# A change to a kernel

A Trainium2 kernel in raw Bass. Each change is traced through the code before it is run; then its result is given, and at the end why.

## The inputs

From the reference program:

~~~python
D_MODEL = 1024
BATCH = 1
SEQ = 256
DEPTH = 2
CHUNK = 64
Q_BLOCK = 128
PLE_DIM = 256
D_FF = 2816
CONV_DIM = 512
CONV_GROUPS = 8
CONV_K = 3
N_HEADS = 8
NOPE_DIM = 128
ROPE_DIM = 64
V_DIM = 128
Q_LORA = 384
KV_LORA = 256
ROPE_THETA = 10000.0
EPS = 1e-6
QK_DIM = NOPE_DIM + ROPE_DIM
ATTN_SCALE = QK_DIM ** -0.5
IN_SPLITS = (CONV_DIM, CONV_DIM, CONV_DIM, Q_LORA, KV_LORA, ROPE_DIM, D_MODEL, D_MODEL)
IN_COLS = sum(IN_SPLITS)
GLA_HEADS = 4
GLA_DK = D_MODEL // 2 // GLA_HEADS
GLA_DV = D_MODEL // GLA_HEADS
GLA_GATE_RANK = 16
GLA_TAU = 16.0
GLA_CHUNK = 64
NSA_HEADS = 16
NSA_GROUPS = 4
NSA_HPG = NSA_HEADS // NSA_GROUPS
NSA_HEAD_DIM = D_MODEL // NSA_HEADS
CMP_BLOCK = 32
CMP_STRIDE = 16
CMP_HIDDEN = 256
SLC_BLOCK = 64
SLC_TOP_N = 16
WINDOW = 512
ROPE_THETA_2 = 500000.0
ROT_DIM = NSA_HEAD_DIM // 4
N_EXPERTS = 16
N_EXPERT_GROUPS = 4
EXPERTS_PER_GROUP = N_EXPERTS // N_EXPERT_GROUPS
TOP_K = 2
D_FF_EXPERT = D_MODEL // 4
DN_ALPHA = (2 * DEPTH) ** 0.25
def setup_inputs(seed=0):
    out = dict(first_inputs(seed))
    for name, value in second_inputs(seed + 1).items():
        if name != "x":
            out[name + "_2"] = value
    return out
def setup_inputs(seed=0):
    import zlib
    import numpy as np
    out = dict(_drawn_inputs(seed))
    spreads = {}
    factors = {'nsa_cmp_pe_2': 2.721}
    for name, (base, spread) in spreads.items():
        noise = np.random.default_rng([zlib.crc32(name.encode()), seed]).standard_normal(out[name].shape)
        drawn = base * np.exp(spread * noise) if base else spread * noise
        out[name] = __import__('jax').numpy.asarray(drawn.astype(out[name].dtype))
    for name, factor in factors.items():
        out[name] = (out[name] * factor).astype(out[name].dtype)
    return out
~~~

## The kernel

This version passes the check below. Parts that the changes do not touch are left out, as marked.

~~~python
import math
from contextlib import ExitStack, contextmanager
import numpy as np
import concourse.bass as bass
from concourse import mybir
F32 = mybir.dt.float32
F32R = mybir.dt.float32r
BF16 = mybir.dt.bfloat16
I32 = mybir.dt.int32
ALU = mybir.AluOpType
ACT = mybir.ActivationFunctionType
AX = mybir.AxisListType
P = 128
# ... lines 14 to 16 left out
KD = D // P
# ... lines 18 to 25 left out
GH, GDK, GDV, GRANK, GTAU = 4, 128, 256, 16, 16.0
NHEADS, NG, HPG, DH = 16, 4, 4, 64
# ... lines 28 to 41 left out
MOE_UNITS = 3 * NE
NSA_UNITS = 18
# ... lines 44 to 117 left out
    seen = end[None, None, :] <= pos[:, :, None]
# ... lines 119 to 139 left out
def feed_forward_units(gate, up, down):
    out = []
    for i in range(gate.shape[1] // SIDE):
        s = slice(i * SIDE, (i + 1) * SIDE)
        out += [unit(gate[:, s]), unit(up[:, s])]
        if i:
            out.append(unit(down[(i - 1) * SIDE:i * SIDE]))
    return out + [unit(down[-SIDE:])]
def weight_stream(a):
    units = []
# ... lines 150 to 179 left out
    nk, nv = GH * GDK, GH * GDV
    q, k, v, _, r = np.split(w, np.cumsum([nk, nk, nv, GRANK]), axis=1)
# ... lines 182 to 228 left out
class Seen:
    def __init__(self, who, per_trip):
        self.who, self.per_trip, self.count, self.loops = who, per_trip, {}, []
    def more(self, sem, n=1, tag=""):
        key = sem.name + tag
        self.count[key] = self.count.get(key, 0) + n
        return self.at(sem, tag)
# ... lines 236 to 244 left out
    def loop(self, engine, label, trips):
        before = dict(self.count)
        with engine.Fori(0, trips) as trip:
            self.loops.append((label, trip))
            yield trip
            self.loops.pop()
        for key, n in self.count.items():
# ... lines 252 to 254 left out
def two_blocks(nc, per_trip, stream, consts, masks, smalls, x_in, p_in, pos_in, out):
    n_units = stream.shape[0]
    with ExitStack() as ctx:
# ... lines 258 to 266 left out
        x_hi = sb("x_hi", [P, KD, T], F32R)
        x_lo = sb("x_lo", [P, KD, T], F32R)
        rstd = sb("rstd", [P, T])
        rstd_low = sb("rstd_low", [P, 2, T])
        side = sb("side", [P, 2, T])
# ... lines 272 to 287 left out
        psa = ctx.enter_context(nc.psum_tensor("psa", [P, 4, 512], F32))
        psd = ctx.enter_context(nc.psum_tensor("psd", [P, 4, 512], F32))
        raws = [raw[:, s, :] for s in range(SLOTS)] + [x32[:].rearrange("p k t -> p (k t)")]
        raws += [raw_y[:, s, :] for s in range(2)]
        def psa_of(bank):
            return psa[:, bank, :]
        def psd_of(bank):
            return psd[:, bank, :]
# ... lines 296 to 314 left out
        def by_block(part, kind):
            flat = part[:].rearrange("p k t -> p (k t)")
# ... lines 317 to 328 left out
        g_conv = view(4108, KD, T)
        g_mla = view(6156, KD, T)
# ... lines 331 to 336 left out
        probs1 = view(14860, 3, 384)
# ... lines 338 to 340 left out
        merged = x32
        rope_a, rope_b = side, act_gate
        probs_t1 = [t[:].rearrange("p a t -> p (a t)")[:, 0:384] for t in (side, act_gate)]
# ... lines 344 to 369 left out
        x_flat = [t[:].rearrange("p k t -> p (k t)") for t in (x_hi, x_lo)]
# ... lines 371 to 421 left out
        unit_done = sem("unit_done")
        evac = sem("evac")
# ... lines 424 to 438 left out
        x_ready = sem("x_ready")
# ... lines 440 to 446 left out
        o_done = sem("o_done")
# ... lines 448 to 458 left out
        dve_step = sem("dve_step")
# ... lines 460 to 485 left out
        def pair(bank):
            return psa[:, bank, :].rearrange("p (a t) -> p a t", a=2)
# ... lines 488 to 493 left out
        def four(half, acc=psa):
            return acc[:, 2 * half:2 * half + 2, :].rearrange("p a (b t) -> p (a b) t", b=2)
        @block.sync
        def _(sp):
# ... lines 498 to 508 left out
            def experts(at):
                order = moe_raws(ring[0] % SLOTS)
                fetched = seen.at(lo_done)
                for u, (n, part) in enumerate(MOE_ORDER):
                    r = order[u]
                    earlier = [v for v in range(u) if order[v] == r]
                    if n == NE and part == 0:
# ... lines 516 to 525 left out
                    source = at + 3 * n + part if n < NE else group * (3 * EG) + (at + 3 * (n - NE) + part)
# ... lines 527 to 533 left out
            dense = n_units - 2 * MOE_UNITS - NSA_UNITS
            with seen.loop(sp, "units", dense // SLOTS) as i:
                for j in range(SLOTS):
                    fetch(i * SLOTS + j)
            for j in range(dense // SLOTS * SLOTS, dense):
                fetch(j)
            experts(dense)
            for j in range(NSA_UNITS):
                fetch(dense + MOE_UNITS + j)
            seen.more(turned, 4)
            experts(dense + MOE_UNITS + NSA_UNITS)
# ... lines 545 to 550 left out
        def _(pool):
# ... lines 552 to 579 left out
            for i in range(KD):
                pool.wait_ge(parts_ready, i + 1)
                parts = nsa_parts[:, i % 2].rearrange("p (x b d) -> p x b d", b=2, d=DH)
                pool.tensor_tensor(nsa_sum[:, i % 2].rearrange("p (x d) -> p x d", d=DH), parts[:, :, 0, :],
                                   parts[:, :, 1, :], ALU.add).then_inc(summed, 1)
        @block.scalar
        def _(act):
            seen = Seen("act", per_trip)
            seen.more(unit_done, SLOTS, "result")
            ring = [0]
            def step(ins):
                ins.then_inc(act_step, 1)
                act.wait_ge(act_step, seen.more(act_step))
            moe_ring = []
            def split_hi():
                s = ring[0] % SLOTS
                ring[0] += 1
                if moe_ring:
                    r = moe_ring.pop(0)
                    act.wait_ge(raw_full[r], seen.more(raw_full[r], 16))
                    act.wait_ge(unit_done, seen.more(unit_done, tag="slot"))
# ... lines 601 to 603 left out
                act.wait_ge(unit_done, seen.more(unit_done, tag="slot"))
# ... lines 605 to 619 left out
            def pieces_behind(piece):
# ... lines 621 to 625 left out
                seen.more(unit_done, 4, "result")
# ... lines 627 to 630 left out
            def inverse_root(mean_square, features=D, eps=EPS):
# ... lines 632 to 634 left out
                act.activation(rstd[:], rstd[:], ACT.Exp, scale=-0.5).then_inc(rstd_ready, 1)
            def token_norm(i, z, banks, split=False):
# ... lines 637 to 639 left out
                act.activation(tok_rstd, tok_rstd, ACT.Exp, scale=-0.5).then_inc(tok_rstd_ready, 1)
# ... lines 641 to 655 left out
                def high(j):
                    lo, hi = PIECES[j]
                    act.activation(x_hi[:, lo:hi, :], h[:, lo:hi, :], ACT.Copy).then_inc(xh_ready, 1)
# ... lines 659 to 667 left out
            def units(n, after=None):
                for j in range(n):
                    split_hi()
                    done = seen.more(unit_done, tag="result")
                    if after is not None:
                        act.wait_ge(unit_done, done)
                        after(j)
            def feed_forward(label, trips, hid_to=y_hi):
                def trip(first):
# ... lines 677 to 681 left out
                    seen.more(unit_done, tag="result")
                    act.activation(act_gate[:], act_gate[:], ACT.Silu).then_inc(silu_done, 1)
                    split_hi()
                    seen.more(unit_done, tag="result")
                    if not first:
                        split_hi()
                        act.wait_ge(unit_done, seen.more(unit_done, tag="result"))
                    act.wait_ge(side_ready, seen.more(side_ready))
                    act.activation(hid_to[:, 0:2, :], side[:], ACT.Copy).then_inc(hid_hi, 1)
# ... lines 691 to 694 left out
                seen.more(unit_done, tag="result")
            def moe(last):
# ... lines 697 to 701 left out
                def slots(k, part):
                    act.wait_ge(gathered, seen.more(gathered))
                    bs = gather_blocks[part]
                    act.activation(slots_x[:, bs, 0, k, :],
                                   gather_banks[(2 * k + part) % 6][:, 0:P * (bs.stop - bs.start)].rearrange(
                                       "p (b s) -> p b s", s=P), ACT.Copy).then_inc(slots_hi, 1)
                def silu(n):
                    two = n < 2 or (n > EG and n % EG == 1)
                    act.wait_ge(unit_done, seen.more(unit_done, 2 if two else 3, "result"))
# ... lines 711 to 715 left out
                def out_hi(b):
                    for half in range(2):
                        if half == 0:
                            act.wait_ge(moe_out, seen.more(moe_out))
                        else:
                            act.wait_ge(unit_done, seen.more(unit_done, 1 if b < EG else 2, "result"))
# ... lines 722 to 732 left out
                for k in range(KD):
                    for part in range(2):
                        slots(k, part)
# ... lines 736 to 753 left out
            def attention(items, scale, probs, probs_t):
                act.preload_act_table(ACT.Exp)
                for t in range(items + 4):
                    if 0 <= t - 2 < items:
                        act.wait_ge(t_done, seen.more(t_done))
                        act.activation(probs_t[t % 2], psd[:, t % 2, 0:384], ACT.Copy).then_inc(pt_ready, 1)
                    if t < items:
                        act.wait_ge(nmax_ready, seen.more(nmax_ready))
                        b = 8 * (t % 4)
                        act.activation(probs[:, t % 3, 0:P], psa[:, t % 4, 0:P], ACT.Exp,
                                       bias=stats[:, b + 2:b + 3], scale=scale, accum_out=stats[:, b + 4:b + 5])
                        act.activation(probs[:, t % 3, P:384], psa[:, t % 4, P:384], ACT.Exp,
                                       bias=stats[:, b + 3:b + 4], scale=scale,
                                       accum_out=stats[:, b + 5:b + 6]).then_inc(exp_done, 1)
                    if 0 <= t - 4:
                        i = t - 4
                        act.wait_ge(pv_done, seen.more(pv_done))
                        act.activation(y_hi[:, i, :], psd[:, 2 + i % 2, 0:T], ACT.Copy).then_inc(xh_ready, 1)
            operand(gain_in, x_hi)
            split_hi()
            split_hi()
            squares()
            with seen.loop(act, "layers", DEPTH) as l:
                feed_forward("ffn1", FF_TRIPS)
                operand(gain("mix"), x_hi)
# ... lines 779 to 793 left out
                act.activation(rstd_low[:], rstd_low[:], ACT.Exp, scale=-0.5).then_inc(rstd_ready, 1)
# ... lines 795 to 799 left out
                act.activation(g_conv, g_conv, ACT.Sigmoid).then_inc(act_out, 1)
                units(4)
                split_x([(0, 4)], conv_c, x_hi)
                act.wait_ge(for_act, seen.more(for_act))
                act.activation(g_mla, g_mla, ACT.Sigmoid).then_inc(act_out, 1)
                units(1)
# ... lines 806 to 813 stand in the diff
                act.activation(x_hi[:, 6:8, :], p_all[:, bass.ds(l * 2, 2), :], ACT.Copy).then_inc(act_out, 1)
                feed_forward("ffn2", FF_TRIPS, x_hi)
                operand(gain("ple"), y_hi)
                units(2, lambda j: act.activation(g_mla[:, 4 * j:4 * j + 4, :], four(j), ACT.Copy).then_inc(gate_out, 1))
                squares()
                split_hi()
                inverse_root(psd[:, 3, 0:T])
                act.preload_act_table(ACT.Sigmoid)
                for j in range(4):
# ... lines 823 to 825 left out
                    gj = g_conv[:, 2 * j:2 * j + 2, :]
                    act.activation(gj, gj, ACT.Sigmoid).then_inc(gate_out, 1)
                    if j > 0:
                        operand_piece(j - 1, gain_in, x_hi)
                operand_piece(3, gain_in, x_hi)
                seen.more(unit_done, 4, "result")
# ... lines 832 to 838 left out
            step(act.activation(gla_t, gla_t, ACT.Exp, scale=-1.0))
# ... lines 840 to 842 left out
            act.activation(gla_eb, gla_b, ACT.Exp, scale=1.0 / GTAU)
            act.activation(gla_z, gla_b, ACT.Exp, scale=-1.0 / GTAU)
            act.activation(gla_kend, gla_t, ACT.Exp, scale=1.0 / GTAU).then_inc(act_out, 1)
# ... lines 846 to 850 left out
            for i in range(GH):
                act.wait_ge(pe_to_act, seen.more(pe_to_act))
                act.activation(sq8[:, 2 * i:2 * i + 2, :], pair(i), ACT.Square).then_inc(head_squared, 1)
# ... lines 854 to 857 left out
            act.activation(gla_rs, gla_rs, ACT.Exp, scale=-0.5).then_inc(rstd_ready, 1)
# ... lines 859 to 881 left out
            act.preload_act_table(ACT.Exp)
            act.wait_ge(for_act, seen.more(for_act))
            act.activation(nsa_p, nsa_s, ACT.Exp).then_inc(act_out, 1)
            units(1)
            split_hi()
            act.wait_ge(unit_done, seen.more(unit_done, tag="result"))
# ... lines 888 to 890 left out
            ins.then_inc(evac, 1)
            act.wait_ge(pe_to_act, seen.more(pe_to_act))
            act.activation(nsa_pt, four(1, psd), ACT.Copy).then_inc(pt_copied, 1)
            items = 2 * NHEADS
            for t in range(items + 7):
                if 0 <= t - 2 < items:
# ... lines 897 to 900 left out
                if t < items:
# ... lines 902 to 904 left out
                    act.activation(nsa_probs[:, t % 3, 0:P], psa[:, t % 3, 0:P], ACT.Exp,
                                   bias=nsa_top[:, t % 4, 0:1], accum_out=nsa_den[:, i % 2, c:c + 1])
                    act.activation(nsa_probs[:, t % 3, P:384], psa[:, t % 3, P:384], ACT.Exp,
# ... lines 908 to 919 left out
        def _(dve):
            seen = Seen("dve", per_trip)
            seen.more(unit_done, SLOTS, "result")
            ring = [0]
            def step(ins):
                ins.then_inc(dve_step, 1)
                dve.wait_ge(dve_step, seen.more(dve_step))
            def mark(signal):
                dve.drain().then_inc(signal, 1)
            def settle():
                dve.drain()
# ... lines 931 to 942 left out
            def split_x(pieces, src, hi, lo, to=0):
                for a, b in pieces:
                    dve.wait_ge(xh_ready, seen.more(xh_ready))
                    dve.tensor_tensor(lo[:, to + a:to + b, :], src[:, a:b, :], hi[:, to + a:to + b, :],
                                      ALU.subtract).then_inc(x_ready, 1)
            def operand_lo(j, gains, to):
# ... lines 949 to 953 left out
                ins.then_inc(x_ready, 1)
# ... lines 955 to 962 left out
            def moments_of(banks_of_piece, j):
                for tt, bank in banks_of_piece:
                    dve.bn_stats(parts_bn[:, tt, j, :], bank)
            def token_norm(i, z, banks, chunks, split=False):
                settle()
# ... lines 968 to 986 left out
                if split:
                    settle()
                    split_x(PIECES, h, x_hi, x_lo)
            def units(n, after, early=False):
                for j in range(n):
                    late_split = early and j == n - 1
                    if not late_split:
                        split_lo()
                    done = seen.more(unit_done, tag="result")
                    if after is not None:
                        settle()
                        dve.wait_ge(unit_done, done)
                        ins = after(j)
                        if ins is not None:
                            ins.then_inc(evac, 1)
                    if late_split:
                        split_lo()
            def feed_forward(label, trips, hid=(y_hi, y_lo), after=None):
                def trip(first):
                    split_lo()
                    settle()
                    if first:
                        wait_rstd()
                    dve.wait_ge(unit_done, seen.more(unit_done, tag="result"))
                    times_rstd(act_gate[:], pair(0)).then_inc(gate_scaled, 1)
                    split_lo()
                    dve.wait_ge(unit_done, seen.more(unit_done, tag="result"))
                    step(times_rstd(side[:], pair(1)))
                    dve.wait_ge(silu_done, seen.more(silu_done))
                    dve.tensor_tensor(side[:], side[:], act_gate[:], ALU.mult).then_inc(side_ready, 1)
                    if not first:
                        split_lo()
                        seen.more(unit_done, tag="result")
                    dve.wait_ge(hid_hi, seen.more(hid_hi))
                    dve.tensor_tensor(hid[1][:, 0:2, :], side[:], hid[0][:, 0:2, :],
# ... lines 1022 to 1026 left out
                settle()
                for b in range(4):
                    if b < 3:
                        dve.wait_ge(bank_done, seen.more(bank_done))
                    else:
                        dve.wait_ge(unit_done, seen.more(unit_done, tag="result"))
# ... lines 1033 to 1038 left out
            def copy_to(dst, width=2):
                return lambda j: dve.tensor_copy(dst[:, 2 * j:2 * j + width, :], pair(j % 4)[:, 0:width, :])
            def attention(items, scale, probs):
                for t in range(items + 5):
                    if 0 <= t - 5:
                        i = t - 5
                        dve.wait_ge(xh_ready, seen.more(xh_ready))
                        dve.tensor_tensor(y_lo[:, i, :], psd[:, 2 + i % 2, 0:T], y_hi[:, i, :],
                                          ALU.subtract).then_inc(o_done, 1)
                    if t < items:
                        b, s = 8 * (t % 4), t % 4
                        dve.wait_ge(s_done, seen.more(s_done))
                        dve.tensor_reduce(stats[:, b:b + 1], psa[:, s, 0:P], AX.X, ALU.max)
                        step(dve.tensor_reduce(stats[:, b + 1:b + 2], psa[:, s, P:384], AX.X, ALU.max))
                        dve.tensor_scalar(stats[:, b + 2:b + 4], stats[:, b:b + 2], -scale, None,
                                          ALU.mult).then_inc(nmax_ready, 1)
                    if 0 <= t - 1 < items:
                        u = t - 1
                        b = 8 * (u % 4)
                        dve.wait_ge(exp_done, seen.more(exp_done))
                        step(dve.reciprocal(stats[:, b + 6:b + 8], stats[:, b + 4:b + 6]))
                        pu = probs[:, u % 3, :]
                        dve.tensor_scalar(pu[:, 0:P], pu[:, 0:P], stats[:, b + 6:b + 7], None, ALU.mult)
                        dve.tensor_scalar(pu[:, P:384], pu[:, P:384], stats[:, b + 7:b + 8], None,
                                          ALU.mult).then_inc(p_ready, 1)
            dve.memset(zero[:], 0.0).then_inc(for_pe, 1)
            dve.sem_inc(lo_done, 2 * SLOTS)
            dve.sem_inc(unit_done, SLOTS)
            dve.wait_ge(stream_in, 16 * 2)
            dve.tensor_copy(gain_in[:], sml[:, 0:KD]).then_inc(norm_in, 4)
            settle()
            for j in range(4):
                operand_lo(j, gain_in, (x_hi, x_lo))
# ... lines 1072 to 1074 left out
            with seen.loop(dve, "layers", DEPTH) as l:
                settle()
                dve.tensor_copy(cur[:], sml[:, bass.ds(l * LAYER_COLS, LAYER_COLS)])
                dve.tensor_copy(gain_in[:], sml[:, bass.ds(l * LAYER_COLS + LAYER_COLS, KD)])
                feed_forward("ffn1", FF_TRIPS, after=(gain("mix"), (x_hi, x_lo)))
# ... lines 1080 to 1082 left out
                def low(j):
# ... lines 1084 to 1087 left out
                    if j == 3:
                        for to, part in ((second, first), (first, second)):
                            dve.tensor_tensor(k_r[to, 1, :], pair(j)[part, 0, :], rstd[part], ALU.mult)
                    return times_rstd(dst, pair(j)[:, 0:n, :], n)
# ... lines 1092 to 1103 left out
                for part in TURN_PARTS:
                    step(dve.scalar_tensor_tensor(trig_x, trig_n, -part, src, ALU.mult, ALU.add))
# ... lines 1106 to 1109 left out
                units(2, lambda j: times_rstd(conv_c[:, 2 * j:2 * j + 2, :], pair(j)))
                seen.more(sq_ready, 2)
                settle()
# ... lines 1113 to 1118 left out
                def times_c(j):
                    c, z = conv_c[:, 2 * j:2 * j + 2, :], conv_z[:, 2 * j:2 * j + 2, 2:T + 2]
                    step(dve.tensor_tensor(z, pair(2 + j), c, ALU.mult))
                    return times_rstd(z, z)
                units(2, times_c)
                settle()
# ... lines 1125 to 1135 left out
                def times_b(j):
                    c = conv_c[:, 2 * j:2 * j + 2, :]
                    step(dve.tensor_tensor(c, pair(j), c, ALU.mult))
# ... lines 1139 to 1142 left out
                units(4, lambda j: times_rstd(g_conv[:, 2 * j:2 * j + 2, :], pair((2 + j) % 4)))
# ... lines 1144 to 1151 left out
                units(4, lambda j: times_rstd(g_mla[:, 2 * j:2 * j + 2, :], pair((2 + j) % 4)))
                mark(x32_ready)
                mark(for_act)
                split_x([(0, 4)], conv_c, x_hi, x_lo)
                def query(j):
                    c = cos1.unsqueeze(1).broadcast_to([P, 2, T])
                    s = sin1.unsqueeze(1).broadcast_to([P, 2, T])
                    r1, r2 = four(0, psd)[:, 0:2, :], four(0, psd)[:, 2:4, :]
# ... lines 1160 to 1162 left out
                    def combine(to, combined):
                        for e, part in enumerate((first, second)):
                            ins = dve.tensor_tensor(turned_q[to, :, e, :], rope_a[part], rope_b[part], combined)
                        return ins
                    step(combine(first, ALU.subtract))
                    dve.tensor_tensor(rope_a[:], r2, c, ALU.mult)
                    step(dve.tensor_tensor(rope_b[:], r1, s, ALU.mult))
                    return combine(second, ALU.add)
                units(1, query)
# ... lines 1172 to 1183 stand in the diff
                units(4, merge, early=True)
                split_x([PIECES[3]], merged, x_hi, x_lo)
                def residual(j):
                    hj = h[:, 2 * j:2 * j + 2, :]
                    dve.tensor_tensor(hj, hj, pair(j), ALU.add).then_inc(norm_in, 1)
                    if j > 0:
# ... lines 1190 to 1194 left out
                dve.tensor_tensor(x_lo[:, 6:8, :], p_all[:, bass.ds(l * 2, 2), :], x_hi[:, 6:8, :],
                                  ALU.subtract).then_inc(x_ready, 1)
                feed_forward("ffn2", FF_TRIPS, (x_hi, x_lo), after=(gain("ple"), (y_hi, y_lo)))
# ... lines 1198 to 1200 left out
                def add_embedding(j):
                    hj, gj, pj = (t[:, 2 * j:2 * j + 2, :] for t in (h, g_conv, g_mla))
# ... lines 1203 to 1206 left out
                settle()
                wait_rstd()
                for j in range(4):
                    dve.wait_ge(unit_done, seen.more(unit_done, tag="result"))
                    times_rstd(g_conv[:, 2 * j:2 * j + 2, :], pair(j)).then_inc(for_act, 1)
                    if j > 0:
                        add_embedding(j - 1)
                    if j > 1:
                        operand_lo(j - 2, gain_in, (x_hi, x_lo))
# ... lines 1216 to 1218 left out
                operand_lo(2, gain_in, (x_hi, x_lo))
                operand_lo(3, gain_in, (x_hi, x_lo))
                fold_squares()
            split_lo()
            settle()
            wait_rstd()
            dve.wait_ge(unit_done, seen.more(unit_done, tag="result"))
            times_rstd(gla_q[:, 0:2, :], pair(0)).then_inc(evac, 1)
# ... lines 1227 to 1231 left out
            units(1, lambda j: times_rstd(gla_q[:, 2:4, :], pair(1)))
# ... lines 1233 to 1235 left out
            units(1, lambda j: times_rstd(gla_k[:, 0:2, :], pair(2)))
# ... lines 1237 to 1243 left out
            units(1, lambda j: times_rstd(gla_k[:, 2:4, :], pair(3)), early=True)
# ... lines 1245 to 1271 left out
            settle()
# ... lines 1273 to 1285 left out
            def gate_scaled_to(j):
                dst = gla_r[:, 2 * j:2 * j + 2, :]
                times_rstd(dst, pair(j)).then_inc(r_scaled, 1)
# ... lines 1289 to 1304 left out
            for i in range(GH):
                dve.wait_ge(head_squared, i + 1)
                dve.tensor_tensor(x32[:, 2 * i:2 * i + 2, :], pair(i), gla_r[:, 2 * i:2 * i + 2, :],
                                  ALU.mult).then_inc(heads_read, 1)
            settle()
# ... lines 1310 to 1340 left out
            def moe(last):
# ... lines 1342 to 1350 left out
                def slots(k, part):
                    bs = gather_blocks[part]
                    dve.wait_ge(slots_hi, seen.more(slots_hi))
                    dve.tensor_tensor(slots_x[:, bs, 1, k, :],
                                      gather_banks[(2 * k + part) % 6][:, 0:P * (bs.stop - bs.start)].rearrange(
                                          "p (b s) -> p b s", s=P),
                                      slots_x[:, bs, 0, k, :].bitcast(F32), ALU.subtract).then_inc(slots_lo, 1)
                def hidden(n):
                    dve.wait_ge(moe_silu, seen.more(moe_silu))
                    dve.scalar_tensor_tensor(side[:, n % 2, :], act_gate[:, n % 2, :],
# ... lines 1361 to 1407 left out
                for k in range(KD):
                    for part in range(2):
                        slots(k, part)
# ... lines 1411 to 1426 left out
                seen.more(unit_done, 3 * TILES, "result")
# ... lines 1428 to 1433 left out
            def shifted(kind):
                dst = nsa_c32[:, kind].rearrange("p (q s) t -> p q s t", s=2)
                src = pair(kind)
# ... lines 1437 to 1441 left out
            def query_to(j):
                return lambda _: dve.tensor_scalar(nsa_q[:, 2 * j:2 * j + 2, :], pair((2 + j) % 4), DH ** -0.5,
                                                    None, ALU.mult)
            def block_low(a):
                dve.wait_ge(xh_ready, seen.more(xh_ready))
                for i0 in (0, 8):
                    lo, hi = (by_block(part, a)[:, i0:i0 + 8, 0:60].rearrange("p i (c g) -> p i c g", g=NG)
                              for part in (y_lo, y_hi))
                    dve.tensor_tensor(lo, block_tokens(a, i0), hi, ALU.subtract)
                dve.tensor_tensor(by_block(y_lo, a)[:, :, 60:62], pe_both, by_block(y_hi, a)[:, :, 60:62],
                                  ALU.subtract).then_inc(x_ready, 1)
# ... lines 1453 to 1470 left out
            def hidden_rows(kind, bank):
                return lambda _: dve.tensor_copy(nsa_hid_rows[0:CROWS, kind, :], psa[0:CROWS, bank, 0:CHID])
# ... lines 1473 to 1481 left out
            units(1, lambda _: dve.tensor_copy(nsa_k32[:, 0], pair(1)))
# ... lines 1483 to 1495 left out
            units(1, lambda _: dve.tensor_copy(nsa_k32[:, 1], pair(2)))
# ... lines 1497 to 1530 left out
            rope_keys(0, nsa_ks, pair(3))
# ... lines 1532 to 1537 left out
            rope_keys(1, nsa_kw, pair(2))
# ... lines 1539 to 1541 left out
            seen.more(unit_done, tag="result")
            items = 2 * NHEADS
            seen.more(pv_done, DEPTH * NH)
            seen.more(t_done, DEPTH * NH)
            for t in range(items + 8):
                if t >= 11 and (t - 11) % 4 == 0:
                    i = (t - 11) // 4
                    dve.wait_ge(xh_ready, seen.more(xh_ready))
                    dve.tensor_tensor(y_lo[:, i, :], psa[:, 3, 0:T], y_hi[:, i, :], ALU.subtract).then_inc(o_done, 1)
                if t < items:
# ... lines 1552 to 1555 left out
                if 0 <= t - 2 < items:
# ... lines 1557 to 1560 left out
                if t >= 6 and (t - 6) % 4 == 0 and t - 6 < items:
# ... lines 1562 to 1567 left out
                if t >= 7 and (t - 7) % 4 == 0 and t - 7 < items:
                    i = (t - 7) // 4
                    settle()
# ... lines 1571 to 1582 left out
        def _(pe):
# ... lines 1584 to 1586 left out
            pending = []
            def take():
                s = ring[0] % SLOTS
                ring[0] += 1
                pe.wait_ge(lo_done, seen.more(lo_done, 2))
                return s
            def settle(leave=0):
                while len(pending) > leave:
                    signal = pending.pop(0)
                    pe.wait_ge(signal, seen.more(signal))
            def product(out, w, x, first, last, weights_move=False):
                (wh, wl), (xh, xl) = w, x
                for n, (a, b) in enumerate(((wh, xh), (wh, xl), (wl, xh))):
                    lhs, rhs = (b, a) if weights_move else (a, b)
                    ins = pe.matmul(out, lhs, rhs, start=first and n == 0, stop=last and n == 2,
                                    skip_group_check=True)
# ... lines 1603 to 1615 stand in the diff
                ins.then_inc(unit_done, 1)
            def block_of(b, acc=psa):
# ... lines 1618 to 1630 stand in the diff
                for k in range(n):
                    if wait is not None and k % every == 0:
                        pe.wait_ge(wait, seen.more(wait))
                    ins = pe.matmul(out, ones, src[:, k, :], start=k == 0, stop=k == n - 1)
                if signal is not None:
                    ins.then_inc(signal, 1)
            def keep_warm(n, bank):
                for _ in range(n):
                    pe.matmul(bank, zero[:, 0:P], zero[:], start=True, stop=True, skip_group_check=True)
# ... lines 1640 to 1643 left out
            def projected_residual(bank):
                for tt in range(TT):
                    residual(psa[:, bank, tt * T:tt * T + T], tt, (2 * bank, 2 * bank + 1), first=tt == 0)
            def out_projection(first_wait=(), ready=x_ready, late_residual=False):
                for j in range(4):
                    s = take()
                    if j == 3 and late_residual:
                        projected_residual(3)
                    for tt in range(TT):
                        t0 = slice(tt * P, tt * P + P)
                        for k in range(KD):
                            if j == 0 and tt == 0 and k in first_wait:
                                pe.wait_ge(ready, seen.more(ready))
                            ins = product(psa[:, j, tt * T:tt * T + T], parts(s, k * SIDE, k * SIDE + SIDE),
                                          (y_hi[:, k, t0], y_lo[:, k, t0]), False, k == KD - 1, True)
                    ins.then_inc(unit_done, 1)
            def token_norm(banks):
                keep_warm(12, banks[3])
                for half, ready in enumerate((first_normal, second_normal)):
                    pe.wait_ge(ready, seen.more(ready))
# ... lines 1664 to 1669 left out
            def feed_forward(label, trips, operand=x, hid=y):
                def gate_up(bank, waits=()):
                    columns([block_of(2 * bank), block_of(2 * bank + 1)], KD, operand, 0, waits)
                def down(last):
                    pe.wait_ge(hid_ready, seen.more(hid_ready))
                    s = take()
                    for b in range(KD):
                        for k in range(2):
                            c = k * D + b * P
                            out = psd[:, b // 2, (b % 2) * T:(b % 2) * T + T]
                            ins = product(out, parts(s, c, c + P), (hid[0][:, k, :], hid[1][:, k, :]),
# ... lines 1681 to 1683 left out
                    ins.then_inc(unit_done, 1)
# ... lines 1685 to 1700 left out
            def moe():
# ... lines 1702 to 1709 left out
                for j, piece in enumerate(PIECES):
                    ready = (even_normed, odd_normed)[j % 2]
                    pe.wait_ge(ready, seen.more(ready))
# ... lines 1713 to 1735 left out
                for k in range(KD):
                    for part in range(2):
                        bs, at = gather_blocks[part], 2 * k + part
# ... lines 1739 to 1747 left out
                def gate_up(n, part):
                    s, b = take(), n // EG
                    for j in range(4):
                        k = 4 * part + j
                        ins = product(psa[:, n % 2, :], parts(s, 512 * j, 512 * j + 512),
                                      (slots_x[:, b, 0, k, :], slots_x[:, b, 1, k, :]), k == 0, k == KD - 1, True)
                    ins.then_inc(unit_done, 1)
                def turn(n):
                    pe.wait_ge(moe_hid, seen.more(moe_hid))
                    for k in range(2):
                        ins = pe.transpose(psa[:, 2 + n % 2, k * P:k * P + P], side[:, n % 2, k * P:k * P + P], ident)
                    ins.then_inc(moe_turned, 1)
                def down(n):
# ... lines 1761 to 1764 left out
                    s = take()
                    for half in range(2):
                        for k in range(2):
                            c = k * D + 512 * half
                            ins = product(psd[:, 2 * (b % 2) + half, :], parts(s, c, c + 512),
# ... lines 1770 to 1773 left out
                    ins.then_inc(unit_done, 1)
# ... lines 1775 to 1813 left out
                    residual(scatter_banks[piece], piece % 2, range(4 * (piece // 2), 4 * (piece // 2) + 4))
                for piece in range(4):
                    if piece % 2 == 0:
                        pe.wait_ge(moe_out_lo, seen.more(moe_out_lo))
                    scatter(piece, (EG,)).then_inc(z_done, 1)
            def diagonal(out, mask):
                by_tile = "p (x c) -> p x c"
# ... lines 1821 to 1827 stand in the diff
                    for tt in range(TT):
                        keys = P * (tt + 1)
                        terms = scores(t, tt, keys)
                        for n, (a, b) in enumerate(terms):
                            ins = pe.matmul(out[:, P * tt:P * tt + keys], a, b, start=False,
                                            stop=tt == 1 and n == len(terms) - 1, skip_group_check=True)
                    ins.then_inc(s_done, 1)
                def turn(t):
                    pe.wait_ge(p_ready, seen.more(p_ready))
                    for i in range(3):
                        ins = pe.transpose(psd[:, t % 2, P * i:P * i + P], probs[:, t % 3, P * i:P * i + P], ident)
                    ins.then_inc(t_done, 1)
                def weigh(t):
                    pe.wait_ge(pt_ready, seen.more(pt_ready))
                    if t >= 2:
                        pe.wait_ge(o_done, seen.more(o_done))
                    out = psd[:, 2 + t % 2, 0:T]
                    v0, v1 = lhs_v(t)
                    pe.matmul(out, v0, probs_t[t % 2][:, 0:T], start=True, stop=False, skip_group_check=True)
                    pe.matmul(out[:, P:T], v1, probs_t[t % 2][:, T:384], start=False, stop=True,
                              skip_group_check=True).then_inc(pv_done, 1)
                for t in range(items + 3):
                    if t < items:
# ... lines 1851 to 1861 stand in the diff
            seen.more(sq_ready)
            with seen.loop(pe, "layers", DEPTH):
                feed_forward("ffn1", FF_TRIPS)
                for j, n in enumerate((2, 1, 2, 1)):
                    dense(1, KD, n, x, first_wait=STARTS if j == 0 else (), bank=j)
                    if j == 0:
                        stat(psd[:, 3, 0:T], x32, 2, wait=folded)
                dense(2, KD, 2, x)
                seen.more(sq_ready)
                stat(psd[:, 0, 0:T], x32, 3, signal=None, wait=sq_ready)
                stat(psd[:, 0, T:2 * T], x32[:, 3:5, :], 2, wait=sq_ready)
                dense(4 + 8, KD, 2, x, bank=2)
                pe.wait_ge(x_ready, seen.more(x_ready, 2))
                dense(1, 3, 4, y, k0=4, acc=psd)
                settle(1)
                for b0 in (0, 4):
                    columns([block_of(b0 + i) for i in range(4)], 3, y, 4)
                    pending.append(act_evac)
                settle(2)
                columns([block_of(b, psd) for b in range(KD)], 2, y)
                pending.append(act_evac)
                settle(1)
                s = take()
                for tt in range(TT):
                    for half in range(2):
                        for k in range(2):
                            t0 = slice(tt * P, tt * P + P)
                            c = k * D + 512 * half
                            ins = product(psa[:, 2 * tt + half, :], parts(s, c, c + 512),
# ... lines 1891 to 1906 stand in the diff
                feed_forward("ffn2", FF_TRIPS, y, x)
                seen.more(x_ready)
                dense(2, 2, 4, x, signal=gate_out, k0=6)
                settle(1)
                for j in range(4):
                    if j == 2:
                        settle()
                    dense(1, KD, 2, y, signal=None, first_wait=STARTS if j == 0 else (), bank=j)
# ... lines 1915 to 1919 left out
            dense(1, KD, 2, x, first_wait=STARTS)
            stat(psa[:, 3, 0:T], x32, 2, wait=folded)
            dense(1, KD, 2, x, bank=1)
# ... lines 1923 to 1927 left out
            dense(1, KD, 2, x, bank=2)
# ... lines 1929 to 1936 left out
            dense(1, KD, 2, x, bank=3)
            settle()
            for m in range(4):
                s = take()
                for k in range(2):
                    kt = 2 * m + k
                    for tt in range(TT):
                        t0 = slice(tt * P, tt * P + P)
                        for half in range(2):
                            c = k * D + 512 * half
                            ins = product(psa[:, 2 * tt + half, :], parts(s, c, c + 512),
                                          (x_hi[:, kt, t0], x_lo[:, kt, t0]), kt == 0, kt == KD - 1, True)
                ins.then_inc(unit_done, 1)
            pending.append(evac)
# ... lines 1951 to 1962 left out
            settle()
            for i in range(GH):
                if i % 2 == 0:
                    dense(1, KD, 2, x, signal=r_scaled, bank=i // 2)
# ... lines 1967 to 1976 left out
            dense(2, KD, 2, x, signal=r_scaled, bank=2)
            pe.wait_ge(for_pe, seen.more(for_pe, 2))
            settle()
# ... lines 1980 to 1998 left out
            for bank in range(4):
                pe.wait_ge(heads_read, bank + 1)
                projected_residual(bank)
# ... lines 2002 to 2011 left out
            dense(2 + 4, KD, 2, x, first_wait=STARTS)
            settle(3)
# ... lines 2014 to 2019 left out
            def compressed(kind, m, bank):
                s = take()
                for k in range(8):
                    i = 8 * m + k
                    operand = by_block(y_hi, kind)[:, i, :], by_block(y_lo, kind)[:, i, :]
                    ins = product(psa[0:CROWS, bank, 0:CHID], parts(s, k * CHID, k * CHID + CHID), operand,
                                  i == 0, i == 15, True)
                ins.then_inc(unit_done, 1)
            settle(2)
            pe.wait_ge(x_ready, seen.more(x_ready))
# ... lines 2030 to 2033 left out
            settle()
            pending.append(evac)
            pe.wait_ge(x_ready, seen.more(x_ready))
            compressed(1, 0, 0)
            compressed(1, 1, 0)
            pending.append(evac)
            dense(1, KD, 2, x, bank=1)
            settle(1)
# ... lines 2042 to 2047 left out
            dense(1, KD, 2, x, bank=2)
# ... lines 2049 to 2061 left out
            settle()
# ... lines 2063 to 2072 left out
            for m in range(2):
                s = take()
                for k in range(4):
                    kt = 4 * m + k
                    for tt in range(TT):
                        t0 = slice(tt * P, tt * P + P)
                        ins = product(psa[:, tt, :], parts(s, 512 * k, 512 * k + 512),
                                      (x_hi[:, kt, t0], x_lo[:, kt, t0]), kt == 0, kt == KD - 1, True)
                ins.then_inc(unit_done, 1)
            pending.append(evac)
# ... lines 2083 to 2088 left out
            settle()
# ... lines 2090 to 2122 left out
            def nsa_gather(i):
                if i >= 1:
                    pe.wait_ge(o_done, seen.more(o_done))
# ... lines 2126 to 2133 left out
            items = 2 * NHEADS
            seen.more(exp_done, DEPTH * NH)
            for t in range(items + 6):
                if t < items:
                    nsa_score(t)
                if 0 <= t - 2 < items:
                    nsa_turn(t - 2)
                if 0 <= t - 3 < items:
                    nsa_weigh(t - 3)
                if t == items + 3:
                    for bank in range(3):
                        projected_residual(bank)
                if t >= 9 and (t - 9) % 4 == 0:
                    nsa_gather((t - 9) // 4)
            out_projection((KD - 1,), o_done, late_residual=True)
# ... lines 2149 to 2151 left out
def kernel(**inputs):
    import concourse.bacc as bacc
    from concourse.bass_utils import run_bass_kernel_spmd
    a = {name: np.asarray(v) for name, v in inputs.items()}
# ... lines 2156 to 2166 left out
    def program(per_trip):
        nc = bacc.Bacc("TRN2", target_bir_lowering=False, num_devices=1)
        aps = [nc.dram_tensor(n, v.shape, mybir.dt.from_np(v.dtype), kind="ExternalInput").ap()
               for n, v in arrays.items()]
# ... lines 2171 to 2179 left out
~~~

## The check

Each version is built for the chip and then run in the instruction-level simulator with its race detector on. The run must end, and the outputs must be finite and agree with the reference within bounds. A version can fail by a data race, a semaphore race, a deadlock, NaN or inf, wrong values, a read of memory that it has not written, or a refusal by the build. The simulator fills memory that was never written with NaN and refuses most reads of bytes that still belong to an earlier tile.

## Change 1, to the kernel above

~~~diff
--- before.py
+++ after.py
@@ -806,8 +806,9 @@
                 units(2, lambda j: act.activation(q_n[:, 4 * j:4 * j + 4, :], four(j), ACT.Copy).then_inc(act_evac, 1))
                 units(1, lambda j: act.activation(keys_n, psd[:].rearrange("p a (b t) -> p (a b) t", b=2),
                                                   ACT.Copy).then_inc(act_evac, 1))
-                units(1 + 2)
+                units(1 + 1)
                 attention(NH, SCALE, probs1, probs_t1)
+                units(1)
                 pieces_behind(lambda j: split_x([PIECES[j]], merged, x_hi))
                 pieces_behind(lambda j: operand_piece(j, gain("ffn2"), y_hi))
                 squares()
@@ -1172,12 +1173,12 @@
                 units(3, None)
                 units(1, lambda j: dve.tensor_copy(vals, psa[:].rearrange("p (a b) t -> p a (b t)", a=2)))
                 dve.wait_ge(act_out, seen.more(act_out, 2))
-                units(2, lambda j: dve.tensor_tensor(merged[:, 4 * j:4 * j + 4, :], four(j, psd),
-                                                     g_conv[:, 4 * j:4 * j + 4, :], ALU.mult))
+                units(1, lambda j: dve.tensor_tensor(merged[:, 0:4, :], four(0, psd), g_conv[:, 0:4, :], ALU.mult))
                 attention(NH, SCALE, probs1)
+                units(1, lambda j: dve.tensor_tensor(merged[:, 4:8, :], four(0), g_conv[:, 4:8, :], ALU.mult))
                 def merge(j):
                     m = merged[:, 2 * j:2 * j + 2, :]
-                    step(dve.tensor_tensor(side[:], pair(j), g_mla[:, 2 * j:2 * j + 2, :], ALU.mult))
+                    step(dve.tensor_tensor(side[:], pair((2 + j) % 4), g_mla[:, 2 * j:2 * j + 2, :], ALU.mult))
                     dve.tensor_tensor(m, m, side[:], ALU.add).then_inc(x32_ready, 1)
                     if j > 0:
                         split_x([PIECES[j - 1]], merged, x_hi, x_lo)
@@ -1603,13 +1604,13 @@
                 return ins
             def parts(s, a, b):
                 return w_hi[:, s, a:b], w_lo[:, s, a:b]
-            def columns(outs, nk, x, k0=0, first_wait=()):
+            def columns(outs, nk, x, k0=0, first_wait=(), ready=x_ready):
                 s = take()
                 n = len(outs)
                 for j, out in enumerate(outs):
                     for k in range(nk):
                         if j == 0 and k in first_wait:
-                            pe.wait_ge(x_ready, seen.more(x_ready))
+                            pe.wait_ge(ready, seen.more(ready))
                         c = (k * n + j) * P
                         ins = product(out, parts(s, c, c + P), (x[0][:, k0 + k, :], x[1][:, k0 + k, :]),
                                       k == 0, k == nk - 1)
@@ -1618,13 +1619,13 @@
                 return acc[:, b // 2, (b % 2) * T:(b % 2) * T + T]
             x, y = (x_hi, x_lo), (y_hi, y_lo)
             def dense(n, nk, blocks, operand, signal=evac, first_wait=(), k0=0, bank=0,
-                      acc=psa):
+                      acc=psa, ready=x_ready):
                 banks = max(1, blocks // 2)
                 for j in range(n):
                     settle(4 // banks - 1)
                     b0 = 2 * ((bank + j * banks) % 4)
                     columns([block_of(b0 + i, acc) for i in range(blocks)], nk, operand, k0,
-                            first_wait if j == 0 else ())
+                            first_wait if j == 0 else (), ready)
                     if signal is not None:
                         pending.append(signal)
             def stat(out, src, n=KD, signal=stat_done, wait=None, every=KD):
@@ -1821,7 +1822,7 @@
                 pe.matmul(out.rearrange(by_tile, c=P)[:, 0:3:2, :], ident_bf[:],
                           mask_bf[:, mask * 384:mask * 384 + 384].rearrange(by_tile, c=P)[:, 0:3:2, :], start=True,
                           stop=False, skip_group_check=True)
-            def attention(items, mask, scores, lhs_v, probs, probs_t):
+            def attention(items, mask, scores, lhs_v, probs, probs_t, meanwhile):
                 def score(t):
                     out = psa[:, t % 4, 0:384]
                     diagonal(out, mask)
@@ -1851,11 +1852,12 @@
                         score(t)
                     if t == 2:
                         settle()
+                    if t >= items:
+                        meanwhile(t - items)
                     if 0 <= t - 2 < items:
                         turn(t - 2)
                     if 0 <= t - 3:
                         weigh(t - 3)
-                pe.wait_ge(o_done, seen.more(o_done, 2))
             pe.wait_ge(for_pe, seen.more(for_pe))
             keep_warm(44, psa_of(2))
             seen.more(norm_in, 4)
@@ -1891,16 +1893,30 @@
                                           (y_hi[:, k, t0], y_lo[:, k, t0]), k == 0, k == 1, True)
                 ins.then_inc(unit_done, 1)
                 pending.append(evac)
-                dense(2, 4, 4, x, first_wait=(0,), acc=psd)
+                dense(1, 4, 4, x, first_wait=(0,), acc=psd)
                 pe.wait_ge(pool_ready, 1)
-                settle(2)
+                settle(1)
+                rest = []
+                def convolved(part):
+                    if part == 0:
+                        rest.append(take())
+                    for j in ((0, 1), (2,), (3,))[part]:
+                        for k in range(4):
+                            c = (4 * k + j) * P
+                            ins = product(block_of(j), parts(rest[0], c, c + P), (x_hi[:, k, :], x_lo[:, k, :]),
+                                          k == 0, k == 3)
+                    if part == 2:
+                        ins.then_inc(unit_done, 1)
+                        pending.append(evac)
                 def mla_scores(t, tt, keys):
                     q = slice(tt * P, tt * P + P)
                     return [(q_n[:, t, q], keys_n[:, t, 0:keys]),
                             (q_rot[:, t // 2, q], k_rot[:, t % 2, 0:keys])]
                 attention(NH, 0, mla_scores, lambda t: [vals[:, k, t * VD:t * VD + VD] for k in range(TT)],
-                          probs1, probs_t1)
-                dense(4, KD, 2, y, signal=None)
+                          probs1, probs_t1, convolved)
+                dense(2, KD, 2, y, signal=None, first_wait=(KD - 2, KD - 1), bank=2, ready=o_done)
+                settle()
+                dense(2, KD, 2, y, signal=None)
                 keep_warm(8, psd_of(0))
                 dense(4, KD, 2, x, signal=None, first_wait=STARTS)
                 keep_warm(8, psd_of(0))
~~~

### Trace

1. Hunks in order.
- ACT: `units(1 + 2)` becomes `units(1 + 1)`, `attention`, `units(1)`. Touches the ACT split position and `unit_done` tags.
- DVE: the gated merge of conv output is split. `merged[:, 0:4]` comes from `four(0, psd)` before attention, `merged[:, 4:8]` from `four(0)` (psa banks 0, 1) after it. `merge` reads `pair((2 + j) % 4)`, so banks 2, 3, 0, 1.
- `columns` and `dense` gain `ready`, default `x_ready`.
- PE attention: `meanwhile(t - items)` is called for t >= items, and the closing `o_done` wait of 2 is removed.
- PE caller: one psd conv unit, `settle(1)`, `convolved` for the second conv unit, then `dense(2, ..., bank=2, ready=o_done)`, `settle()`, `dense(2, ...)`. The following `dense(4, KD, 2, x, signal=None, first_wait=STARTS)` is unchanged.

2. Is the pending list right before attention? The keys unit leaves one `act_evac`, and the values unit appends `evac`. `dense(1, 4, 4, ...)` has banks = 2 and runs `settle(1)`, which waits for the keys copy. It then writes psd banks 0, 1 and appends `evac`. The new `settle(1)` waits for the values copy, so `score(0)` may write psa. At t = 2 `settle()` waits for the conv evacuation before `turn(0)` writes psd bank 0. DVE signals `evac` in the same order: values, conv 0, conv 1. Closed.

3. `convolved` with items = 8: `for t in range(items + 3)` gives t = 8, 9, 10, so parts 0, 1, 2. Part 0 writes blocks 0, 1 (bank 0), parts 1 and 2 write blocks 2, 3 (bank 1). Bank 0 last held item 4, bank 1 item 5. `turn(5)` at t = 7 waited on the sixth `p_ready`, which DVE gives only after `exp_done` of item 5 and after its own reductions. Both banks are free. Columns follow c = (4k + j) * 128, the same as (k * n + j) * P with n = 4. Each block is one full group of 4 k values, 12 matmuls, before the next block of its bank opens. Part 2 raises `unit_done` once. Closed.

4. Can `take()` at t = 8 starve? DVE has run `units` through conv 0, ACT has run `units(1 + 1)`. Each call splits a unit some lead L ahead of the result it counts. In DVE `units`, the `early` form waits for the result before the split, so L must be at least 1 there. ACT does two `split_hi()` calls before the layer loop. Conv 1 is then split before attention. The bodies that fix the lead exactly at this point are partly left out. The visible calls do not show a deadlock.

5. `o_done`: `weigh(2..7)` waits six times. `dense(2, ..., first_wait=(KD - 2, KD - 1), ready=o_done)` waits for 7 at k = 6 and 8 at k = 7, in j = 0 only. Block j = 1 runs later on the same queue. Items 0 to 5 are covered by the sixth wait. The total stays 8 a layer. Closed.

6. Banks 2, 3 for the first two y units: last scores there are items 6 and 7. `turn(7)` at t = 9 waited for the eighth `p_ready`, after both exps. Then `settle()` waits for conv 1's `evac`, so banks 0, 1 may be rewritten by y units 2, 3. Closed.

7. `x_hi`/`x_lo` planes 0:4 are now read during attention. Their next write is `split_x(... merged ...)` behind `x32_ready` of `merge(0)`, which waits for `unit_done` of y unit 0. PE completes matmuls in program order, as the Trainium skill states in "TensorE: Matmul & The Clock Gate". `g_conv` spans 4108 to 6156 and `probs1` starts at 14860, so probabilities do not touch the gates. `merged[:, 4:8]` is written by DVE and read by `merge(2)`; `settle()` drains between. `side` also serves as `probs_t1`, but the last `o_done` on DVE follows ACT's wait on `pv_done`. Closed.

8. What comes after the y units? Before the change `merge(0)` read bank 0. Now `merge(0)` reads bank 2, `merge(1)` bank 3, `merge(2)` bank 0, `merge(3)` bank 1. The x projection still starts at bank 0: `b0 = 2 * ((bank + j * banks) % 4)` = 0. The y units used `signal=None`, so `pending` is empty and `settle(3)` waits for nothing. The only guards before its k = 0 matmul are `take()` and the first `x_ready`.

9. When does that first `x_ready` come? In `merge(1)`: `if j > 0: split_x([PIECES[j - 1]], merged, x_hi, x_lo)` signals piece 0 after banks 2 and 3 were read. `merge(2)`, which reads bank 0, comes later. In the old form this signal followed the bank 0 read; now it precedes it. PE may write bank 0 with `start=True` while `merge(2)` still reads it. Bank 1 is safe: x unit 1 needs all four pieces, signalled after `merge(3)` read it.

10. Does `take()` close it? x unit 0 is y unit 4. `units(4, merge, early=True)` splits y unit j + L before `merge(j)` for j = 0, 1, 2, and y unit 3 + L after `merge(3)`. With L = 1 the split of unit 4 follows `merge(3)` and hides the hazard. With L = 2 it precedes `merge(2)` and gives no protection. ACT starts with two splits ahead, and `feed_forward` on DVE splits before each visible result, which fits L = 2. The DVE lines that set its lead are left out, so this is strong but not certain.

11. Timing: `merge(2)` normally runs while PE computes y unit 3, and `keep_warm(8, psd_of(0))` adds delay. That is no ordering; a detector that follows semaphores still sees the write and the read as unordered. The page "PSUM — Partial Sum Buffer" of the Trainium skill asks for semaphore guards by bank × quadrant between TensorE and VectorE.

12. Later code: `residual(j)` reads `pair(j)` in order for the x units, unchanged. Counts of `unit_done`, `evac` and `o_done` balance per layer.

13. The attention overlap holds. The riskiest place is the reuse of bank 0 by the x projection, released by an `x_ready` that now precedes `merge(2)`. Only a lead of one unit on DVE would close it. The forecast is an unordered PE write against a DVE read of psa bank 0.

Verdict before the run: it fails with a data race (chance of passing: 36 in 100).

### Result

The version failed with a data race.

~~~text
PsumBankConflict: PSUM bank conflict (core 0): PE WRITE(psa) and the earlier DVE READ(psa) both use PSUM bank 0, partitions 0-31, and nothing orders them: the earlier instruction is DVE instruction #334 and engine PE is only synchronized with DVE instructions through #333.
Prior Instruction I-3453 : DVE TensorTensor wait:S[unit_done]>=R[DVE_tmp_3450] out=[dt.float32@side_set:[[512, 128], [1, 512]]] in=[dt.float32@psa_set:[[2048, 128], [1, 512]], dt.float32@arena_49_set+7180:[[16384, 128], [1, 512]]] op=AluOpType.mult  update:S[dve_step]++1
Current Instruction I-7243 :  PE Matmult wait:S[x_ready]>=R[PE_tmp_7240] out=[dt.float32@psa_set:[[2048, 128], [1, 256]]] in=[dt.float32r@x_hi_set:[[2048, 128], [1, 256]], dt.float32r@w_hi_set+4096:[[6144, 128], [1, 128]]] start_tensor_calc=True stop_tensor_calc=False tile_size=(128, 128) tile_position=(0, 0) 
~~~

## Trying a fix

Steps 9 and 10 found this. Offset 7180 is 6156 + 4 * 256, the `g_mla` operand of `merge(2)`, DVE #334; PE's `x_ready` wait reaches only #333. The second `x_ready` follows that read, so both must precede the bank 0 matmul.

~~~diff
--- before.py
+++ after.py
@@ -1919,5 +1919,6 @@
                 dense(2, KD, 2, y, signal=None)
                 keep_warm(8, psd_of(0))
-                dense(4, KD, 2, x, signal=None, first_wait=STARTS)
+                pe.wait_ge(x_ready, seen.more(x_ready, 2))
+                dense(4, KD, 2, x, signal=None, first_wait=sorted(STARTS)[2:])
                 keep_warm(8, psd_of(0))
                 feed_forward("ffn2", FF_TRIPS, y, x)
~~~

Piece 1 is signalled inside `merge(2)`, after its `step` on bank 0. Bank 1 follows all four pieces. The awaited merges need only y units already issued, so no cycle appears. The total stays four if `STARTS` holds four starts, which its left-out definition must confirm. Later banks keep their order. The main remaining risk is a second fault in the moved attention work that the first message hid. Chance of passing: 86 in 100.

The patched version passed the check.

The run bears out the fault and the patch: two `x_ready` signals before the first x matmul put the bank 0 read ahead of its overwrite. This cures the fault. It gives up starting that unit on piece 0 alone, and keeps change 1 whole. The try ascribed #333 to the `x_ready` wait, which the message does not: `units` calls `split_lo()` and `settle()` between piece 0's `split_x` and `merge(2)`, so that signal lies further back, and the reach to #333 fits the `lo_done` wait of `take()`. Neither wait reaches #334. Withholding piece 0's `split_x` until `merge(2)` has read bank 0 is another place. The forecast's count of four assumed the left-out `STARTS`; the patched version was not run on a chip.

## Why change 1 failed

The deciding rule is on the Trainium skill's page "PSUM — Partial Sum Buffer": TensorE and VectorE accesses to one bank × quadrant need ordering. Before the change `merge(0)` read bank 0 ahead of the first `x_ready`, so that signal covered the reuse. On a chip nothing holds the matmul back either: if it meets the read, the page gives `PSUM_COLLISION` and wrong data, and if it comes first, `merge(2)` reads x partial sums.

The trace in hindsight. The forecast was right. Steps 8 to 10 decided it, and they hold.

Step 10 rested on left-out lines for the split lead. The result settles what mattered: PE's synchronization with DVE ended before the read, so `take()` gave no later ordering, which fits L = 2 and excludes L = 1. Step 4 also left the lead open; the patched version keeps the same split positions and passed, so no deadlock arises there. The claim in step 11 that `merge(2)` normally runs during y unit 3 is a timing guess that no run tested. No second fault showed.

To carry over. When a change rotates the PSUM banks of one projection, pair each bank's last VectorE or ScalarE access with the waits that come before the next projection's first write to it. Check that at least one of those waits needs a signal that shows that access complete, such as the increment on the access itself or on a later compute instruction or drain of its engine.
